# A change to a kernel

A Trainium2 kernel in raw Bass. Each change is traced through the code before it is run; then its result is given, and at the end why.

## The inputs

From the reference program:

~~~python
D_MODEL = 1024
BATCH = 1
SEQ = 512
DEPTH = 1
DEC_BATCH = 1
DEC_SEQ = 32
PAST_LEN = 512
CHUNK = 64
N_HEADS = 16
Q_LORA = 256
KV_LORA = 128
NOPE_DIM = 64
ROPE_DIM = 32
V_DIM = 64
QK_DIM = NOPE_DIM + ROPE_DIM
ROPE_THETA = 10000.0
Q_BLOCK = 128
LRU_WIDTH = D_MODEL
LRU_BLOCKS = 8
LRU_BLOCK_W = LRU_WIDTH // LRU_BLOCKS
LRU_CONV_W = 4
RG_C = 8.0
D_FF = 2816
FFN_CONV_W = 3
EPS = 1e-6
N_IN = Q_LORA + KV_LORA + ROPE_DIM + LRU_WIDTH + 2 * D_MODEL
IN_SPLITS = (Q_LORA,
             Q_LORA + KV_LORA,
             Q_LORA + KV_LORA + ROPE_DIM,
             Q_LORA + KV_LORA + ROPE_DIM + LRU_WIDTH,
             Q_LORA + KV_LORA + ROPE_DIM + LRU_WIDTH + D_MODEL)
kernel_name = 'hybrid_mla_rglru_convffn_stream_step'
~~~

The reference program's inputs, by name, type and shape:

~~~text
x_prompt: float32 [1, 512, 1024]
x_sample: float32 [1, 32, 1024]
cache_kv_latent: float32 [1, 1, 512, 128]
cache_k_rope: float32 [1, 1, 512, 32]
state_lru_h: float32 [1, 1, 1024]
state_lru_conv: float32 [1, 1, 3, 1024]
state_ffn_conv: float32 [1, 1, 2, 5632]
g_mix_norm: float32 [1, 1024]
w_in: float32 [1, 1024, 3488]
g_q_a: float32 [1, 256]
w_q_b: float32 [1, 256, 1536]
g_kv_a: float32 [1, 128]
w_kv_b: float32 [1, 128, 2048]
g_qn: float32 [1, 64]
g_qr: float32 [1, 32]
g_kn: float32 [1, 64]
g_kr: float32 [1, 32]
lru_conv_w: float32 [1, 4, 1024]
lru_conv_b: float32 [1, 1024]
w_rg: float32 [1, 8, 128, 128]
b_rg: float32 [1, 1024]
w_ig: float32 [1, 8, 128, 128]
b_ig: float32 [1, 1024]
lru_lambda: float32 [1, 1024]
w_out: float32 [1, 1024, 1024]
g_ffn_norm: float32 [1, 1024]
w_up: float32 [1, 1024, 5632]
ffn_conv_w: float32 [1, 3, 5632]
ffn_conv_b: float32 [1, 5632]
w_down: float32 [1, 2816, 1024]
~~~

## The kernel

This version passes the check below. Parts that the changes do not touch are left out, as marked.

~~~python
import numpy as np
import concourse.bass as bass
from concourse import mybir
from concourse.alu_op_type import AluOpType as ALU
F32 = mybir.dt.float32
F32R = mybir.dt.float32r
I32 = mybir.dt.int32
ACT = mybir.ActivationFunctionType
X = mybir.AxisListType.X
P = 128
D = 1024
KD = D // P
SEQ, DEC, PAST = 512, 32, 512
CHUNK = 64
NH, NOPE, ROPE, VD = 16, 64, 32, 64
QK = NOPE + ROPE
HR = ROPE // 2
# ... lines 18 to 26 left out
PAD = 4
S0 = SEQ + PAD
T = S0 + DEC
HT = T // 2
LEAD = 4
NK = SEQ + PAST + DEC
NKT = NK // P + 1
LASTP = P - DEC
NT = SEQ // P
TOK = [(i * P, 0, P) for i in range(NT)] + [(S0, LASTP, DEC)]
NTT = len(TOK)
V_GMIX, V_CW, V_CB, V_BR, V_BI, V_LAM, V_H0, V_CS, V_GFF, V_GQA = 0, 8, 40, 48, 56, 64, 72, 80, 104, 112
# ... lines 39 to 41 left out
V_ALL = V_N + 6 * NU
# ... lines 43 to 54 left out
NP_ = NH // 2
# ... lines 56 to 63 left out
        self.sem, self.n, self.term = sem, 0, 0
    def on(self, instruction, by=1):
        instruction.then_inc(self.sem, by)
        self.n += by
        return self.value()
    def value(self):
        return self.n + self.term if not isinstance(self.term, int) else self.n
# ... lines 71 to 84 left out
def layer(nc, i, c, o):
    from contextlib import ExitStack
    ctx = ExitStack()
    with ctx:
        base = 16512
        def at(name, shape, offset, dtype=F32):
            return nc.alloc_sbuf_tensor_at(name, shape, dtype, offset=base + offset)
        XB = KD * T * 4
        place = 0
        def fixed(name, shape, dtype=F32):
            nonlocal place
            n = int(np.prod(shape[1:])) * 4
            t = at(name, shape, place, dtype)
            place += -(-n // 32) * 32
            return t
        ident = fixed("ident", [P, P])
# ... lines 101 to 103 left out
        gkn = fixed("gkn", [P, 1])
        gqn = fixed("gqn", [P, 1])
        vec = fixed("vec", [P, V_ALL])
        zero = fixed("zero", [P, 4])
# ... lines 108 to 115 left out
        U = fixed("U", [P, KD, LEAD + T])
# ... lines 117 to 120 left out
        KT = fixed("KT", [P, 4, NK])
        qt_at = place
        QT = fixed("QT", [P, 4, T])
        xs = place
        xnh = fixed("xnh", [P, KD, T], F32R)
# ... lines 126 to 153 stand in the diff
        junk2 = at("junk2", [P, NTT, QL], zone)
        vrows = at("vrows", [P, 4, P], region + D * 4)
        dgx = at("dgx", [P, NTT, P], region + D * 4 + 4 * P * 4)
# ... lines 157 to 163 stand in the diff
        place = region
        x2h = fixed("x2h", [P, KD, T], F32R)
        x2l = fixed("x2l", [P, KD, T], F32R)
        assert region + 2 * XB <= kt_at - NK * 4
# ... lines 168 to 178 left out
        place = max(att_end, ffn_end)
        st = fixed("st", [P, 8, KD])
        st2 = fixed("st2", [P, 4, NU])
        ynat = at("ynat", [P, 2, 5, P], region)
        yT = at("yT", [P, 2, T], region + 2 * 5 * P * 4)
# ... lines 184 to 192 stand in the diff
            return PS[:, 3 + 2 * h, :]
        def rows(h):
            return slice(h * VD, (h + 1) * VD)
# ... lines 196 to 201 left out
        def sem(name):
            return ctx.enter_context(nc.semaphore(name))
# ... lines 204 to 212 left out
        s_free = sem("product_evacuated")
        s_dve, s_act, s_pool = sem("dve_step"), sem("act_step"), sem("pool_step")
        s_vecT, s_vec = sem("vectors_transposed"), sem("vectors_ready")
# ... lines 216 to 222 stand in the diff
        s_lt, s_lte, s_lta, s_rope4 = sem("latent_transposed"), sem("latent_columns"), sem("latent_columns_left"), sem("key_rope_copied")
        s_tap, s_uc, s_spe, s_sp = sem("conv_first_tap"), sem("conv_ready"), sem("exp_minus_lambda"), sem("softplus_ready")
# ... lines 225 to 230 stand in the diff
        s_kq, s_kqf = sem("kq_product"), sem("kq_evacuated")
        s_v, s_vf = sem("v_product"), sem("v_evacuated")
        s_kqs, s_kqm = sem("kq_squares"), sem("kq_mean")
        s_kn, s_qn, s_qr = sem("k_normed"), sem("q_normed"), sem("q_rotated")
        s_tr, s_trf = sem("kq_transposed"), sem("kq_columns")
# ... lines 236 to 258 left out
        def _(sp):
# ... lines 260 to 304 left out
            sp.wait_ge(s_lte, 5)
            sp.wait_ge(s_lta, 2)
            for s in range(4):
                if s:
                    sp.dma_start(KT[NOPE:QK, s, :], KT[NOPE:QK, 0, :]).then_inc(s_rope4, 16)
                sp.dma_start(KT[QK:QK + NT, s, :], c["kmask"]).then_inc(s_mask, 16)
            for t in range(I_IN + 11, I_G + 5):
# ... lines 312 to 320 stand in the diff
            for p in range(7):
# ... lines 322 to 348 left out
        def _(pool):
            step = Count(s_pool)
# ... lines 351 to 366 left out
            def store_latents():
# ... lines 368 to 372 left out
                pool.wait_ge(s_pool, step.value())
                nc.gpsimd.tensor_tensor(k1, krot[:, 0, :, :], krot[:, 1, :, :], ALU.subtract).then_inc(s_krr, 1)
                nc.gpsimd.tensor_tensor(k2, krot[:, 2, :, :], krot[:, 3, :, :], ALU.add).then_inc(s_krr, 1)
                pool.wait_ge(s_krr, 2)
                for c0, n, dst_p, dst_s in ((QL, KVL, o[2], o[7]), (QL + KVL, ROPE, o[3], o[8])):
                    pool.dma_start(dst_p[0, 0].rearrange("(t p) n -> p t n", p=P), nat[:, 0:NT, c0:c0 + n]).then_inc(s_lout, 16)
# ... lines 379 to 385 stand in the diff
                    for n, (a, b) in enumerate(((q1, cos), (q2, sin), (q1, sin), (q2, cos))):
                        step.on(nc.gpsimd.tensor_tensor(ro[:, n, :, h], a[:, :, h], b, ALU.mult))
                pool.wait_ge(s_pool, step.value())
# ... lines 389 to 392 left out
            def mix(p):
# ... lines 394 to 396 left out
                step.on(nc.gpsimd.tensor_tensor(o_p, o_p, sums[:, :], ALU.mult))
                pool.wait_ge(s_pool, step.value())
# ... lines 399 to 415 stand in the diff
            nc.gpsimd.memset(x2ss[:, :], 0.0).then_inc(s_x2z, 1)
            pool.wait_ge(s_x2z, 1)
            with pool.Fori(0, 2) as it:
                for r in range(4):
                    pool.wait_ge(s_x2q, it * 4 + (r + 1))
                    pool.wait_ge(s_ss2, it * 4 + r)
                    nc.gpsimd.tensor_tensor(x2ss[:, :], x2ss[:, :], sq2[:, r % 2, :], ALU.add).then_inc(s_ss2, 1)
# ... lines 423 to 449 left out
        def _(act):
            step = Count(s_act)
            def link(ins):
                act.wait_ge(s_act, step.on(ins))
# ... lines 454 to 489 left out
            for t in range(NTT):
# ... lines 491 to 494 left out
                nc.scalar.activation(nat[:, t, :], PS[:, 3 + t, 0:LAT], ACT.Copy, scale=small[:, 3, t:t + 1])
                nc.scalar.activation(junk2[:, t, :], PS[:, 3 + t, 0:QL], ACT.Square, scale=small[:, 3, t:t + 1],
                                     accum_out=small[:, 0, t:t + 1]).then_inc(s_nat, 1)
            split_hi(I_IN + 1, I_IN + 1, 32)
# ... lines 499 to 504 stand in the diff
                                     bias=vec[:, V_CB + n:V_CB + n + 1]).then_inc(s_tap, 1)
# ... lines 506 to 511 stand in the diff
                nc.scalar.activation(halves(tmp[:, n % 2, :]), PS[:, 6:8, 0:HT], ACT.Sigmoid, bias=vec[:, V_BI + n:V_BI + n + 1]).then_inc(s_lrui, 1)
# ... lines 513 to 518 stand in the diff
                act.wait_ge(s_lt, t + 3)
                bank = PS[:, 4 + t, :]
                for a in range(NQ):
                    nc.scalar.activation(cqT[:, a, c0:c0 + n], bank[:, a * P:a * P + n], ACT.Copy, scale=vec[:, V_GQA + a:V_GQA + a + 1])
                nc.scalar.activation(latT[:, c0:c0 + n], bank[:, 2 * P:2 * P + n], ACT.Copy)
                nc.scalar.activation(KT[NOPE:QK, 0, c0:c0 + n], bank[NOPE:QK, 3 * P:3 * P + n], ACT.Copy).then_inc(s_lta, 1)
            def lru_exp(n):
                a_n = U[:, n, LEAD:]
                act.wait_ge(s_lrut, n + 1)
                step.on(nc.scalar.activation(a_n, a_n, ACT.Exp, scale=la_s[:, n:n + 1]))
            def lru_square(n, value):
# ... lines 530 to 552 stand in the diff
                nc.scalar.activation(g_n, g_n, ACT.Tanh, scale=0.5).then_inc(s_gt, 1)
            def loaded(t):
                return 16 * (t // 4 + 1)
            def split_item(t):
# ... lines 557 to 587 stand in the diff
                tiles, p0 = (4, 0) if u < 2 else (1, LASTP)
                dst = V[p0:, q % 2, 4 * u:4 * u + tiles, 0:3:2, :]
                nc.scalar.activation(dst, PS[p0:, bank, 0:tiles * P].rearrange("p (t h n) -> p t h n", h=2, n=VD), ACT.Copy).then_inc(s_vf, 1)
# ... lines 591 to 601 left out
            def probs_columns(p, n):
# ... lines 603 to 607 left out
                nc.scalar.activation(PT[:, b, 0:w], PS[:, 6 + b, 0:w], ACT.Copy).then_inc(s_ptf, 1)
            def head_sums(p, h):
# ... lines 610 to 612 left out
                nc.scalar.activation(sums[rows(h), 0:SEQ], values_bank(h)[rows(1 - h), :], ACT.Copy).then_inc(s_sum, 1)
            def mixed_hi(m):
                act.wait_ge(s_mix, m + 1)
# ... lines 616 to 621 stand in the diff
                    if n < 8:
# ... lines 623 to 633 left out
                    if n == 5 and p < 7:
# ... lines 635 to 640 stand in the diff
                            squares_queries(p + 2)
                    if n == 6:
                        if following:
                            evacuate_v(p + 1, 0, 1)
# ... lines 645 to 656 left out
            for g, (kind, n) in enumerate(FIRST[:10]):
# ... lines 658 to 663 left out
                if kind != "U":
                    act.wait_ge(s_free, g + 1)
# ... lines 666 to 685 stand in the diff
                evacuate_kq(1, u, 4 + u)
            split_item(I_IN + 13)
            act.wait_ge(s_free, 12)
            gate_tanh(gate("B", 1))
# ... lines 690 to 698 stand in the diff
                attend(p)
            mixed_hi(7)
            with act.Fori(0, 2) as it:
                for r in range(4):
                    m = it * 4 + r
                    act.wait_ge(s_ss2, it * 4 + (r - 1) if r else it * 3)
                    act.wait_ge(s_free, it * 4 + (G_OUT + r + 1))
                    x_m = one(xT, m, slice(None))[:, 0]
                    nc.scalar.activation(one(x2h, m, slice(None))[:, 0], x_m, ACT.Copy,
                                         scale=vec[:, bass.ds(it * 4 + (V_GFF + r), 1)]).then_inc(s_xh, 1)
# ... lines 709 to 741 left out
        def _(dve):
            step = Count(s_dve)
            tt, ts, stt = nc.vector.tensor_tensor, nc.vector.tensor_scalar, nc.vector.scalar_tensor_tensor
            def link(ins):
                dve.wait_ge(s_dve, step.on(ins))
# ... lines 747 to 787 left out
            e, q, q2, acc, mxl_ = (small[:, 4 + n // 4, 8 * (n % 4):8 * (n % 4) + 8] for n in range(5))
# ... lines 789 to 813 left out
            def latent_tile(t):
# ... lines 815 to 817 left out
                stt(nat[:, t, QL + KVL:], nat[:, t, QL + KVL:], rs[2], bc[:, KVL + QK:], ALU.mult, ALU.mult).then_inc(s_nn, 1)
            def conv(n):
                u_n, c_n = U[:, n, :], uc(n)
                w = [vec[:, V_CW + 8 * j + n:V_CW + 8 * j + n + 1] for j in range(4)]
# ... lines 822 to 838 stand in the diff
                dve.wait_ge(s_iu, n + 1)
                tt(uc(n), th(n), uc(n), ALU.mult).then_inc(s_bt, 1)
            def gated_input(n):
                dve.wait_ge(s_lrui, n + 1)
                tt(uc(n), tmp[:, n % 2, :], uc(n), ALU.mult).then_inc(s_iu, 1)
            def past_columns():
                dve.wait_ge(s_lt, 1)
                nc.vector.tensor_copy(latT[:, SEQ:SEQ + PAST], PS[:, 4, :]).then_inc(s_lte, 1)
# ... lines 847 to 860 left out
            def key_sums(q):
                dve.wait_ge(s_kqs, q * 2 + 1)
                nc.vector.tensor_reduce(small[:, 0, 0:NKH], sq3, X, ALU.add).then_inc(s_kqm, 1)
            def query_sums(q):
                dve.wait_ge(s_kqs, q * 2 + 2)
                nc.vector.tensor_reduce(small[:, 0, NKH:NKH + NQH], sq4[:, :, 0:NOPE], X, ALU.add)
                link(nc.vector.tensor_reduce(small[:, 0, NKH + NQH:NKH + 2 * NQH], sq4[:, :, NOPE:], X, ALU.add))
                ts(small[:, 0, 0:NKH + NQH], small[:, 0, 0:NKH + NQH], 1.0 / NOPE, EPS, ALU.mult, ALU.add)
                ts(small[:, 0, NKH + NQH:NKH + 2 * NQH], small[:, 0, NKH + NQH:NKH + 2 * NQH], 1.0 / ROPE, EPS,
                   ALU.mult, ALU.add).then_inc(s_kqm, 1)
            def inverse_roots(q):
# ... lines 872 to 882 stand in the diff
                tt(qn3[:, :, 0:NOPE], qn3[:, :, 0:NOPE], y[:, NKH:NKH + NQH].to_broadcast([P, NQH, NOPE]), ALU.mult).then_inc(s_qn, 1)
            def columns(q, v, bank):
                par, bank = q % 2, PS[:, bank, :]
                dve.wait_ge(s_tr, q * 5 + (v + 1))
                if v < 3:
                    k0, c0, n = (v * 512, 0, 512) if v < 2 else (SEQ + PAST, LASTP, DEC)
                    for h in range(2):
                        ins = ts(KT[0:NOPE, 2 * par + h, k0:k0 + n], bank[h * NOPE:(h + 1) * NOPE, c0:c0 + n],
                                 gkn[h * NOPE:(h + 1) * NOPE, :], None, ALU.mult)
                        if v == 2:
                            ins = nc.vector.tensor_copy(QT[0:QK, 2 * par + h, S0:], bank[0:QK, P + h * DEC:P + (h + 1) * DEC])
                else:
                    ins = nc.vector.tensor_copy(QT[0:QK, 2 * par + v - 3, 0:SEQ], bank[0:QK, :])
                ins.then_inc(s_trf, 1)
# ... lines 897 to 925 left out
            def gated_sample(p):
                dve.wait_ge(s_pv, 9 * p + 9)
                for h in range(2):
                    bank = PS[:, 6 + p % 2, SEQ - R2 + h * DEC:SEQ - R2 + (h + 1) * DEC]
                    g_p = gate("A", p)[rows(h), S0:]
                    stt(g_p, g_p, 1.0, bank[rows(h), :], ALU.add, ALU.mult)
                    last = nc.vector.tensor_copy(sums[rows(h), S0:], bank[rows(1 - h), :])
# ... lines 933 to 938 stand in the diff
                cols = slice(j * HT, (j + 1) * HT)
# ... lines 940 to 947 left out
            def attend(p):
                kq, following = p + 2 < NP_, p + 1 < NP_
                gate_items = fills(p)
                for n in range(9):
# ... lines 952 to 955 left out
                    elif following:
# ... lines 957 to 969 stand in the diff
                    if n == 2 and p == 0:
                        normalise_queries(1)
# ... lines 972 to 979 left out
                    if n == 4:
# ... lines 981 to 983 left out
                        if 1 <= p <= 5:
# ... lines 985 to 990 stand in the diff
                    if n == 7:
# ... lines 992 to 1013 left out
            def evacuate_first(g):
                kind, n = FIRST[g]
                dve.wait_ge(s_used, I_IN + g + 1)
                dst = U[:, n, LEAD:] if kind == "U" else gate(kind, n)
# ... lines 1018 to 1024 left out
            for g in range(9):
# ... lines 1026 to 1038 left out
                    gated_input(g - 4)
                if kind == "U":
# ... lines 1041 to 1092 stand in the diff
            sums_inverse(7, 1)
            dve.wait_ge(s_ri, NP_)
            o_p, h_p = gate("A", 7), U[:, 7, LEAD:]
            dve.wait_ge(s_o, 3 * NP_)
            link(tt(o_p, o_p, sums[:, :], ALU.mult))
            dve.wait_ge(s_hb, NP_)
            tt(h_p, h_p, o_p, ALU.add).then_inc(s_mix, 1)
# ... lines 1100 to 1115 left out
            with Loop(dve, NU // 4, [(step, 16)]) as it:
                for r in range(4):
                    j, is_value = divmod(r, 2)
                    u_r = upx[:, r, :]
                    dst = uct[:, 2 * is_value + j, :]
# ... lines 1121 to 1134 left out
                    tail = u_r[:, LEAD + T - 72:].rearrange("p (a b) -> p a b", b=36)[:, :, 34:36]
# ... lines 1136 to 1148 left out
        def _(pe):
# ... lines 1150 to 1246 left out
            def transpose_kq(q, v, bank):
                par, bank = q % 2, PS[:, bank, :]
                if v == 0:
                    pe.wait_ge(s_kn, q + 1)
                if v == 2:
                    pe.wait_ge(s_qr, q + 1)
# ... lines 1253 to 1267 stand in the diff
                    pe.wait_ge(s_wv[q % 2], 32 * (q // 2) + 32)
                for a in range(TILES[u]):
                    t = 4 * u + a
                    k0 = t * P if t < NKT - 1 else NK - P
                    last = mm(PS[:, bank, a * P:(a + 1) * P], latT[:, k0:k0 + P], wkv[:, q % 2, 1, :], start=True, stop=True)
                last.then_inc(s_v, 1)
# ... lines 1274 to 1281 left out
            def scores(p, n):
                h, t = divmod(n, 4)
                if p or n >= 2:
# ... lines 1285 to 1291 stand in the diff
                       start=True, stop=True).then_inc(s_s, 1)
                else:
# ... lines 1294 to 1312 left out
            def values(p, n):
                h, t = divmod(n, 4)
                par, b = p % 2, (n + p) % 2
# ... lines 1316 to 1321 stand in the diff
                if n < 8:
                    for a in range(t + 1):
                        last = mm(values_bank(h)[:, t * P:(t + 1) * P], V[:, par, a, h:h + 2, :].rearrange("p h n -> p (h n)"),
                                  PT[:, b, a * P:(a + 1) * P], start=(a == 0), stop=(a == t))
                else:
                    for h in range(2):
                        dst = PS[:, 6 + b, SEQ - R2 + h * DEC:SEQ - R2 + (h + 1) * DEC]
# ... lines 1329 to 1333 left out
            def attend(p):
                kq, following = p + 2 < NP_, p + 1 < NP_
                gate_items = fills(p)
                first, second = gate_items[0] if gate_items else 0, gate_items[1] if len(gate_items) == 2 else 0
                for n in range(9):
# ... lines 1339 to 1350 left out
                    if kq and n in (1, 2):
                        for u in (2 * n, 2 * n + 1):
                            pe.wait_ge(s_kqf, 6 * (p + 2) + u - 1)
                            keys_queries(p + 2, u, u % 2)
                    if following and n == 3:
                        for v in range(2):
                            if kq:
                                pe.wait_ge(s_kqf, 6 * (p + 2) + 5 + v)
# ... lines 1359 to 1380 stand in the diff
                        gate_half(second, 1)
                if following:
                    for u in (1, 2):
# ... lines 1384 to 1390 stand in the diff
                values(p, 8)
            pe.wait_ge(s_rs, 1)
            for g, (kind, n) in enumerate(FIRST):
                if g == 1:
                    pe.wait_ge(s_nat, 1)
                if g >= 2:
                    pe.wait_ge(s_free, g - 1)
# ... lines 1398 to 1418 left out
                if g == 9:
# ... lines 1420 to 1424 left out
                    for u in (4, 5):
                        pe.wait_ge(s_kqf, u - 3)
# ... lines 1427 to 1430 left out
                keys_queries(1, u, 4 + u)
# ... lines 1432 to 1450 stand in the diff
                for k in range(k0, k0 + nk):
                    pe.wait_ge(s_ml, k + 1)
                    cols = slice(k * P, (k + 1) * P)
                    for w, x, first in ((hi, mxh, True), (hi, mxl, False), (lo, mxh, False)):
                        for j in range(2):
                            last = mm(PS[:, 2 * r + j, 0:HT], w[:, r, cols], x[:, k, j * HT:(j + 1) * HT],
# ... lines 1457 to 1463 stand in the diff
                    pe.wait_ge(s_o, 3 * NP_ - 2)
                    pe.wait_ge(s_sum, 2 * NP_ - 1)
# ... lines 1466 to 1483 left out
            def y_transpose(m):
# ... lines 1485 to 1490 left out
                for t, (c0, _, n) in enumerate(TOK):
                    dst = PS[0:n, 4 + 2 * s, t * P:(t + 1) * P] if t < NT else PS[0:n, 5 + 2 * s, 0:P]
# ... lines 1493 to 1522 left out
    kmask, qmask = np.zeros((NT, NK), np.float32), np.zeros((NT, T), np.float32)
# ... lines 1524 to 1527 left out
def kernel(**inputs):
# ... lines 1529 to 1534 left out
    for name in _INS:
        a = _np.ascontiguousarray(inputs[name])
        arrays[f"in_{name}_dram"] = a
        ins[name] = nc.dram_tensor(f"in_{name}_dram", a.shape, _mybir.dt.from_np(a.dtype), kind="ExternalInput").ap()
# ... lines 1539 to 1541 left out
    for n, shape in enumerate(_OUTS):
        outs.append(nc.dram_tensor(f"out_{n}_dram", shape, _mybir.dt.float32, kind="ExternalOutput").ap())
# ... lines 1544 to 1546 left out
~~~

## The check

Each version is built for the chip and then run in the instruction-level simulator with its race detector on. The run must end, and the outputs must be finite and agree with the reference within bounds. A version can fail by a data race, a semaphore race, a deadlock, NaN or inf, wrong values, a read of memory that it has not written, or a refusal by the build. The simulator fills memory that was never written with NaN and refuses most reads of bytes that still belong to an earlier tile.

## Change 1, to the kernel above

~~~diff
--- before.py
+++ after.py
@@ -126,28 +126,33 @@
         xnl = fixed("xnl", [P, KD, T], F32R)
         sums = fixed("sums", [P, T])
         zone = place
-        Kn = fixed("Kn", [P, 2, NKT, 2, NOPE])
-        Qn = fixed("Qn", [P, 2, NTT, 2, QK])
-        place = zone + 2 * 4 * T * 4
+        Kn, Qn, kq_at = [], [], []
+        for s in range(2):
+            kq_at.append(place)
+            Kn.append(fixed(f"Kn{s}", [P, NKT, 2, NOPE]))
+            Qn.append(fixed(f"Qn{s}", [P, NTT, 2, QK]))
         wq = fixed("wq", [P, 2, NQ, 2 * QK])
         wkv = fixed("wkv", [P, 2, 2, 2 * NOPE])
         lru_at = place
         kqs = fixed("kqs", [P, NKT * 2 * NOPE])
         rot = at("rot", [P, 4, NTT * 2, HR], lru_at)
+        v_at = place
         V = fixed("V", [P, 2, NKT, 3, VD])
+        p_at = place
         Pn = fixed("Pn", [P, 3, SEQ])
         PT = fixed("PT", [P, 2, SEQ])
         att_end = place
-        place = zone
-        th0 = fixed("th0", [P, 4, T])
-        uc0 = fixed("uc0", [P, 4, T])
-        place = att_end - (2 * T + 4 * 2 * P + 2 * 4 * T) * 4
-        assert lru_at + NKT * 2 * NOPE * 4 <= place + T * 4
-        tmp = fixed("tmp", [P, 2, T])
-        lruw = fixed("lruw", [P, 4, 2, P])
-        th1 = fixed("th1", [P, 4, T])
-        uc1 = fixed("uc1", [P, 4, T])
-        assert place <= att_end
+        TB = -(-T * 4 // 32) * 32
+        v1_at = v_at + NKT * 3 * VD * 4
+        uc_at = [v1_at, v1_at + TB, lru_at, kq_at[1], v_at, v_at + TB]
+        th_at = [v1_at + 2 * TB, None, lru_at + TB, kq_at[1] + TB, kq_at[1] + 2 * TB, v_at + 2 * TB]
+        assert lru_at + 2 * TB <= v_at and kq_at[1] + 3 * TB <= kq_at[1] + (NKT * 2 * NOPE + NTT * 2 * QK) * 4
+        assert v_at + 3 * TB <= v1_at and v1_at + 3 * TB <= p_at and p_at + 2 * T * 4 + 4 * 2 * P * 4 <= att_end
+        ucs = [at(f"uc{s}", [P, T], uc_at[s]) for s in range(6)]
+        a2 = at("a2", [P, 4, T], qt_at)
+        ths = [a2[:, 3, :] if th_at[s] is None else at(f"th{s}", [P, T], th_at[s]) for s in range(6)]
+        tmp = at("tmp", [P, 2, T], p_at)
+        lruw = at("lruw", [P, 4, 2, P], p_at + 2 * T * 4)
         assert region + D * 4 + 4 * P * 4 + NTT * P * 4 <= region + KD * (LEAD + T) * 4
         xnat = at("xnat", [P, NTT, D], zone)
         junk = at("junk", [P, D], region)
@@ -157,7 +162,6 @@
         nat = at("nat", [P, NTT, LAT], qt_at)
         past = at("past", [P, PAST // P, KVL + ROPE], kt_at + 3 * NK * 4)
         krot = at("krot", [P, 4, NTT, HR], kt_at + 2 * NK * 4)
-        a2 = at("a2", [P, 4, T], qt_at)
         lsq = at("lsq", [P, NTT, KVL + ROPE], zone + NTT * QL * 4)
         mxh = at("mxh", [P, KD, T], xs, F32R)
         mxl = at("mxl", [P, KD, T], xs + XB, F32R)
@@ -184,9 +188,9 @@
         assert base + place <= 229368, base + place
         PS = ctx.enter_context(nc.psum_tensor("PS", [P, 8, 512], F32))
         def th(n):
-            return (th0, th1)[n // 4][:, n % 4, :]
+            return ths[n % 6][:, :]
         def uc(n):
-            return (uc0, uc1)[n // 4][:, n % 4, :]
+            return ucs[n % 6][:, :]
         def gate(kind, m):
             return gates[:, m % 3, "AB".index(kind), :]
         def values_bank(h):
@@ -216,7 +220,7 @@
         s_xTd, s_xTa, s_xTv = sem("x_transposed"), sem("xT_left_half"), sem("xT_right_half")
         s_ss, s_ms, s_rsg = sem("sums_of_squares"), sem("mean_squares"), sem("rsqrt_guess")
         s_rsn, s_rsb, s_rs = sem("x_rms_inverse"), sem("x_rms_spread"), sem("x_rms_ready")
-        s_mask, s_cpre = sem("masks_in"), sem("cleared_first")
+        s_mask, s_mask1, s_cpre = sem("masks_in"), sem("second_masks_in"), sem("cleared_first")
         s_xh, s_xl = sem("x_hi"), sem("x_lo")
         s_nat = sem("latent_evacuated")
         s_latp, s_nn, s_krr = sem("latent_products"), sem("latent_normed"), sem("key_rotated")
@@ -225,6 +229,8 @@
         s_lru, s_lrui, s_lrut, s_iu = sem("lru_gates"), sem("lru_gates_read"), sem("lru_tanh"), sem("lru_gated_input")
         s_a2, s_m2, s_mult, s_bt = sem("lru_a2"), sem("lru_m2"), sem("lru_mult"), sem("lru_b")
         s_rec, s_ends = sem("recurrence_done"), sem("last_states_kept")
+        s_tail, s_cut, s_h0 = sem("conv_tail_kept"), sem("sample_decay_cleared"), sem("sample_state_set")
+        s_tra, s_vones = sem("first_columns_left"), sem("value_ones")
         s_gp, s_gf, s_gt = sem("gate_half_product"), sem("gate_half_evacuated"), sem("gate_tanh")
         s_stT, s_stc = sem("states_transposed"), sem("states_copied")
         s_clear = sem("cleared")
@@ -312,9 +318,12 @@
                 w_in_item(t)
             sp.wait_ge(s_m2, KD)
             sp.wait_ge(s_lout, 64)
-            for s in range(4):
+            for s in range(2):
                 sp.dma_start(QT[QK:QK + NT, s, :], c["qmask"]).then_inc(s_mask, 16)
             key_query_weights(2)
+            sp.wait_ge(s_bt, KD)
+            for s in range(2, 4):
+                sp.dma_start(QT[QK:QK + NT, s, :], c["qmask"]).then_inc(s_mask1, 16)
             w_in_item(I_G + 5)
             key_query_weights(3)
             value_weights(2)
@@ -379,7 +388,7 @@
                     pool.dma_start(dst_s[0, 0], nat[LASTP:P, NT, c0:c0 + n]).then_inc(s_lout, 16)
             store_latents()
             def rotate(q):
-                q1, q2 = Qn[:, q % 2, :, :, NOPE:NOPE + HR], Qn[:, q % 2, :, :, NOPE + HR:]
+                q1, q2 = Qn[q % 2][:, :, :, NOPE:NOPE + HR], Qn[q % 2][:, :, :, NOPE + HR:]
                 ro = rot[:, :, :, :].rearrange("p f (t h) n -> p f t h n", h=2)
                 pool.wait_ge(s_qn, q + 1)
                 for h in range(2):
@@ -399,17 +408,44 @@
                 pool.wait_ge(s_hb, p + 1)
                 nc.gpsimd.tensor_tensor(h_p, h_p, o_p, ALU.add).then_inc(s_mix, 1)
             pool.wait_ge(s_lout, 64)
+            def conv_tail(n):
+                pool.wait_ge(s_free, n + 3)
+                tail = U[:, n, LEAD + T - 72:].rearrange("p (a b) -> p a b", b=36)[:, :, 33:36]
+                nc.gpsimd.tensor_copy(st[:, 2:8, n].rearrange("p (a b) -> p a b", a=2), tail).then_inc(s_tail, 1)
+            def sample_starts(n):
+                pool.wait_ge(s_a2, n + 1)
+                step.on(nc.gpsimd.memset(U[:, n, LEAD + S0 - 1:LEAD + S0], 0.0))
+                pool.wait_ge(s_bt, n + 1)
+                nc.gpsimd.tensor_copy(uc(n)[:, S0 - 1:S0], vec[:, V_H0 + n:V_H0 + n + 1]).then_inc(s_h0, 1)
+            def value_ones(s):
+                nc.gpsimd.memset(V[:, s, :, 1, :], 1.0).then_inc(s_vones, 1)
+                pool.wait_ge(s_vones, s + 1)
+                nc.gpsimd.memset(V[0:LASTP, s, NKT - 1, :, :], 0.0).then_inc(s_clear, 1)
             for n in range(4):
+                conv_tail(n)
                 pool.wait_ge(s_lrui, n + 1)
                 lru_weights(n + 4)
+            conv_tail(4)
+            sample_starts(0)
+            sample_starts(1)
+            conv_tail(5)
+            sample_starts(2)
+            conv_tail(6)
+            conv_tail(7)
+            sample_starts(3)
+            sample_starts(4)
             rotate(0)
-            pool.wait_ge(s_rec, KD)
-            nc.gpsimd.memset(V[:, :, :, 1, :], 1.0).then_inc(s_clear, 1)
-            pool.wait_ge(s_clear, 1)
-            nc.gpsimd.memset(V[0:LASTP, :, NKT - 1, :, :], 0.0).then_inc(s_clear, 1)
+            sample_starts(5)
+            pool.wait_ge(s_rec, 6)
+            value_ones(0)
             for p in range(NP_):
                 if p + 1 < NP_:
                     rotate(p + 1)
+                if p == 0:
+                    sample_starts(6)
+                    sample_starts(7)
+                    pool.wait_ge(s_rec, KD)
+                    value_ones(1)
                 if p:
                     mix(p - 1)
             pool.wait_ge(s_ml, KD)
@@ -499,6 +535,8 @@
             def first_tap(g, n):
                 u_n = U[:, n, :]
                 act.wait_ge(s_free, g + 1)
+                if n >= 6:
+                    act.wait_ge(s_rec, n - 5)
                 link(nc.scalar.activation(u_n[:, LEAD + S0 - 3:LEAD + S0], vec[:, V_CS:V_CS + 24].rearrange("p (j m) -> p m j", j=3)[:, n, :],
                                           ACT.Copy))
                 nc.scalar.activation(uc(n), u_n[:, 1:1 + T], ACT.Identity, scale=vec[:, V_CW + n:V_CW + n + 1],
@@ -506,6 +544,7 @@
             def lru_gates(n):
                 u_n = U[:, n, LEAD:]
                 act.wait_ge(s_lru, n + 1)
+                act.wait_ge(s_tail, n + 1)
                 step.on(nc.scalar.activation(halves(u_n), PS[:, 4:6, 0:HT], ACT.Sigmoid, bias=vec[:, V_BR + n:V_BR + n + 1]))
                 if n >= 2:
                     act.wait_ge(s_iu, n - 1)
@@ -513,6 +552,8 @@
                 act.wait_ge(s_act, step.value())
                 if n == 0:
                     act.wait_ge(s_sp, 1)
+                if n >= 6:
+                    act.wait_ge(s_bt, n - 5)
                 nc.scalar.activation(th(n), u_n, ACT.Tanh, scale=la_s[:, n:n + 1]).then_inc(s_lrut, 1)
             def latent_columns(t):
                 c0, _, n = TOK[t]
@@ -530,23 +571,22 @@
                 act.wait_ge(s_act, value)
                 if n == 0:
                     act.wait_ge(s_lout, 64)
-                if n >= 4:
-                    act.wait_ge(s_m2, n - 3)
-                nc.scalar.activation(a2[:, n % 4, :], U[:, n, LEAD:], ACT.Square).then_inc(s_a2, 1)
-            def lru_exps(half):
-                n = 4 * half
-                for q in range(n, n + 4):
+                if n >= 3:
+                    act.wait_ge(s_m2, n - 2)
+                nc.scalar.activation(a2[:, n % 3, :], U[:, n, LEAD:], ACT.Square).then_inc(s_a2, 1)
+            def lru_exps(first, end):
+                for q in range(first, end):
                     lru_exp(q)
-                    if q > n:
+                    if q > first:
                         lru_square(q - 1, step.value() - 1)
-                lru_square(n + 3, step.value())
-            def last_states(half):
-                act.wait_ge(s_rec, 4 * half + 4)
-                blocks = slice(4 * half, 4 * half + 4)
+                lru_square(end - 1, step.value())
+            def last_states():
+                act.wait_ge(s_rec, KD)
+                blocks = slice(0, KD)
                 ends = U[:, blocks, LEAD + T - 72:].rearrange("p n (a b) -> p n a b", b=36)[:, :, :, 35]
                 nc.scalar.activation(st[:, 0:2, blocks].rearrange("p a n -> p n a"), ends, ACT.Copy).then_inc(s_ends, 1)
-            def lru_mults(half):
-                for n in range(4 * half, 4 * half + 4):
+            def lru_mults(first, end):
+                for n in range(first, end):
                     act.wait_ge(s_m2, n + 1)
                     nc.scalar.activation(th(n), th(n), ACT.Sqrt, scale=-1.0).then_inc(s_mult, 1)
             def gate_tanh(g_n):
@@ -557,31 +597,36 @@
                 split_hi(t, t, loaded(t))
             def evacuate_kq(q, u, bank):
                 act.wait_ge(s_kq, q * 6 + (u + 1))
+                if u == 0 and q == 1:
+                    act.wait_ge(s_rec, 4)
+                    act.wait_ge(s_bt, 5)
                 if u == 0 and q >= 2:
                     act.wait_ge(s_tr, q * 5 - 5)
                 tiles = TILES[u]
                 if u < 3:
-                    dst = Kn[:, q % 2, 4 * u:4 * u + tiles, :, :].rearrange("p t h n -> p (t h n)")
+                    dst = Kn[q % 2][:, 4 * u:4 * u + tiles, :, :].rearrange("p t h n -> p (t h n)")
                     nc.scalar.activation(dst, PS[:, bank, 0:tiles * P], ACT.Copy).then_inc(s_kqf, 1)
                 else:
                     t0 = 2 * (u - 3)
-                    dst = Qn[:, q % 2, t0:t0 + tiles, :, :].rearrange("p t h n -> p (t h n)")
+                    dst = Qn[q % 2][:, t0:t0 + tiles, :, :].rearrange("p t h n -> p (t h n)")
                     nc.scalar.activation(dst, PS[:, bank, 0:tiles * 2 * QK], ACT.Copy).then_inc(s_kqf, 1)
             def squares_keys(q):
-                kn3 = Kn[:, q % 2, :, :, :].rearrange("p t h n -> p (t h n)")
+                kn3 = Kn[q % 2][:, :, :, :].rearrange("p t h n -> p (t h n)")
                 act.wait_ge(s_kqf, q * 6 + 3)
                 if q == 0:
-                    act.wait_ge(s_iu, KD - 1)
+                    act.wait_ge(s_rec, 3)
                 else:
                     act.wait_ge(s_kqm, q * 2)
                     act.wait_ge(s_qr, q)
                 nc.scalar.activation(kqs[:, :], kn3, ACT.Square).then_inc(s_kqs, 1)
             def squares_queries(q):
-                qn3 = Qn[:, q % 2, :, :, :].rearrange("p t h n -> p (t h n)")
+                qn3 = Qn[q % 2][:, :, :, :].rearrange("p t h n -> p (t h n)")
                 act.wait_ge(s_kqf, q * 6 + 6)
                 act.wait_ge(s_kqm, q * 2 + 1)
                 nc.scalar.activation(kqs[:, 0:NTT * 2 * QK], qn3, ACT.Square).then_inc(s_kqs, 1)
             def evacuate_v(q, u, bank):
+                if u == 0 and q < 2:
+                    act.wait_ge(s_rec, 6 + 2 * q)
                 if u == 0 and q >= 2:
                     act.wait_ge(s_pv, q * 9 - 9)
                 act.wait_ge(s_v, q * 3 + (u + 1))
@@ -616,6 +661,17 @@
                 if m == 0:
                     act.wait_ge(s_used, I_OUT)
                 nc.scalar.activation(mxh[:, m, :], U[:, m, LEAD:], ACT.Copy, scale=0.5).then_inc(s_mh, 1)
+            def columns_left(v, bank):
+                bank = PS[:, bank, :]
+                act.wait_ge(s_tr, v + 1)
+                if v == 1:
+                    for h in range(2):
+                        last = nc.scalar.activation(KT[0:NOPE, h, SEQ:SEQ + PAST], bank[h * NOPE:(h + 1) * NOPE, :], ACT.Copy,
+                                                    scale=gkn[h * NOPE:(h + 1) * NOPE, :])
+                else:
+                    act.wait_ge(s_m2, KD)
+                    last = nc.scalar.activation(QT[0:QK, 0, 0:SEQ], bank[0:QK, :], ACT.Copy)
+                last.then_inc(s_tra, 1)
             def attend(p):
                 kq, following = p + 2 < NP_, p + 1 < NP_
                 for n in range(9):
@@ -635,6 +691,8 @@
                         split_item(18 + 2 * p if p < 5 else 23 + p)
                     if n == 5 and kq:
                         squares_keys(p + 2)
+                    if p == 0 and n == 6:
+                        last_states()
                     if n == 7:
                         head_sums(p, 0)
                         if kq:
@@ -666,20 +724,22 @@
                     gate_tanh(gate(kind, n))
                 if g >= 3:
                     lru_gates(g - 3)
+                if g == 5:
+                    lru_exps(0, 3)
                 if g == 6:
-                    lru_exps(0)
-                if g == 7:
-                    lru_mults(0)
-            act.wait_ge(s_rec, 4)
+                    lru_mults(0, 3)
+                if g == 8:
+                    lru_exps(3, 6)
+                if g == 9:
+                    lru_mults(3, 6)
             for u in range(6):
                 evacuate_kq(0, u, (0, 1, 2, 3, 0, 1)[u])
             squares_keys(0)
             lru_gates(7)
             squares_queries(0)
-            last_states(0)
-            lru_exps(1)
+            lru_exps(6, 8)
             split_item(I_IN + 12)
-            lru_mults(1)
+            lru_mults(6, 8)
             act.wait_ge(s_free, 11)
             gate_tanh(gate("A", 1))
             for u in range(4):
@@ -690,9 +750,10 @@
             for u in range(4, 6):
                 evacuate_kq(1, u, u - 4)
             squares_keys(1)
-            last_states(1)
+            columns_left(1, 5)
+            columns_left(3, 7)
             for u in range(3):
-                evacuate_v(0, u, (0, 1, 5)[u])
+                evacuate_v(0, u, (0, 1, 7)[u])
             exps(0, 0)
             squares_queries(1)
             for p in range(NP_):
@@ -822,17 +883,13 @@
                 dve.wait_ge(s_tap, n + 1)
                 for j in (1, 2):
                     link(stt(c_n, u_n[:, 1 + j:1 + j + T], w[j], c_n, ALU.mult, ALU.add))
-                step.on(stt(c_n, u_n[:, 4:4 + T], w[3], c_n, ALU.mult, ALU.add))
-                tail = u_n[:, LEAD + T - 72:].rearrange("p (a b) -> p a b", b=36)[:, :, 33:36]
-                nc.vector.tensor_copy(st[:, 2:8, n].rearrange("p (a b) -> p a b", a=2), tail).then_inc(s_uc, 1)
+                stt(c_n, u_n[:, 4:4 + T], w[3], c_n, ALU.mult, ALU.add).then_inc(s_uc, 1)
             def lru_m2(n):
                 dve.wait_ge(s_a2, n + 1)
-                stt(th(n), a2[:, n % 4, :], 1.0, th(n), ALU.add, ALU.mult).then_inc(s_m2, 1)
+                stt(th(n), a2[:, n % 3, :], 1.0, th(n), ALU.add, ALU.mult).then_inc(s_m2, 1)
             def recurrence(n):
                 a_n = U[:, n, LEAD:]
-                dve.wait_ge(s_bt, n + 1)
-                step.on(nc.vector.tensor_copy(a_n[:, S0 - 1:S0], zero[:, 0:1]))
-                link(nc.vector.tensor_copy(uc(n)[:, S0 - 1:S0], vec[:, V_H0 + n:V_H0 + n + 1]))
+                dve.wait_ge(s_h0, n + 1)
                 nc.vector.tensor_tensor_scan(a_n, a_n, uc(n), 0.0, ALU.mult, ALU.add).then_inc(s_rec, 1)
             def lru_input(n):
                 dve.wait_ge(s_mult, n + 1)
@@ -872,11 +929,11 @@
                 dve.wait_ge(s_kqm, q * 2 + 2)
                 rsqrt(small[:, 1, 0:38], small[:, 0, 0:38], small[:, 2, 0:38])
             def normalise_keys(q):
-                kn3 = Kn[:, q % 2, :, :, :].rearrange("p t h n -> p (t h) n")
+                kn3 = Kn[q % 2][:, :, :, :].rearrange("p t h n -> p (t h) n")
                 y = small[:, 1, :].unsqueeze(2)
                 tt(kn3, kn3, y[:, 0:NKH].to_broadcast([P, NKH, NOPE]), ALU.mult).then_inc(s_kn, 1)
             def normalise_queries(q):
-                qn3 = Qn[:, q % 2, :, :, :].rearrange("p t h n -> p (t h) n")
+                qn3 = Qn[q % 2][:, :, :, :].rearrange("p t h n -> p (t h) n")
                 y = small[:, 1, :].unsqueeze(2)
                 link(tt(qn3[:, :, NOPE:], qn3[:, :, NOPE:], y[:, NKH + NQH:NKH + 2 * NQH].to_broadcast([P, NQH, ROPE]), ALU.mult))
                 tt(qn3[:, :, NOPE:], qn3[:, :, NOPE:], bc[:, KVL + NOPE:KVL + QK].unsqueeze(1).to_broadcast([P, NQH, ROPE]), ALU.mult)
@@ -933,6 +990,7 @@
                 last.then_inc(s_o, 1)
             def gated_recurrence(p):
                 h_p = U[:, p, LEAD:]
+                dve.wait_ge(s_ends, 1)
                 dve.wait_ge(s_gt, gate_count("B", p))
                 stt(h_p, gate("B", p), 1.0, h_p, ALU.add, ALU.mult).then_inc(s_hb, 1)
             def sums_inverse(p, j):
@@ -957,13 +1015,12 @@
                         row_max(p + 1, n - 7)
                     if n == 0:
                         if p == 0:
-                            key_sums(1)
+                            query_sums(1)
+                            inverse_roots(1)
                         elif following:
                             normalise_keys(p + 1)
                     if n == 1:
                         if p == 0:
-                            query_sums(1)
-                            inverse_roots(1)
                             normalise_keys(1)
                         elif following:
                             normalise_queries(p + 1)
@@ -985,6 +1042,12 @@
                             split_item(17 + 2 * p)
                         if following:
                             gate_half(gate_items[0], 1)
+                    if n == 4 and p == 0:
+                        lru_input(6)
+                        lru_input(7)
+                        recurrence(6)
+                    if n == 5 and p == 0:
+                        recurrence(7)
                     if n == 5 and following:
                         columns(p + 1, 2, 0)
                         columns(p + 1, 3, 1)
@@ -1041,52 +1104,49 @@
                     conv(n)
                 if g:
                     split_item(I_IN + g + 2)
+                if g == 6:
+                    for q in range(3):
+                        lru_m2(q)
                 if g == 7:
-                    for q in range(4):
-                        lru_m2(q)
+                    lru_input(0)
+                    lru_input(1)
+                    recurrence(0)
                 if g == 8:
-                    for q in range(2):
-                        lru_input(q)
-                        recurrence(q)
+                    lru_input(2)
+                    recurrence(1)
+                    recurrence(2)
             evacuate_first(9)
             gated_input(5)
             conv(7)
-            for q in range(2, 4):
-                lru_input(q)
-                recurrence(q)
+            for q in range(3, 6):
+                lru_m2(q)
             split_item(I_IN + 11)
             gated_input(6)
+            lru_input(3)
             key_sums(0)
+            recurrence(3)
+            lru_input(4)
             gated_input(7)
             query_sums(0)
             inverse_roots(0)
-            lru_m2(4)
-            lru_m2(5)
             normalise_keys(0)
+            normalise_queries(0)
+            recurrence(4)
             lru_m2(6)
             lru_m2(7)
-            normalise_queries(0)
+            lru_input(5)
             evacuate_first(10)
             split_item(I_IN + 12)
-            lru_input(4)
-            recurrence(4)
+            recurrence(5)
             evacuate_first(11)
-            lru_input(5)
-            recurrence(5)
             dve.wait_ge(s_rope4, 48)
-            columns(0, 0, 2)
-            columns(0, 1, 3)
-            lru_input(6)
-            recurrence(6)
-            columns(0, 2, 2)
-            columns(0, 3, 3)
-            columns(0, 4, 2)
-            lru_input(7)
-            recurrence(7)
+            columns(0, 0, 4)
+            columns(0, 2, 6)
             split_item(I_IN + 13)
+            columns(0, 4, 3)
+            key_sums(1)
             row_max(0, 0)
             row_max(0, 1)
-            dve.wait_ge(s_ends, 2)
             for p in range(NP_):
                 attend(p)
             sums_inverse(7, 0)
@@ -1253,15 +1313,15 @@
                 if v < 2:
                     for a in range(4):
                         last = nc.tensor.transpose(bank[:, a * P:(a + 1) * P],
-                                                   Kn[:, par, 4 * v + a, :, :].rearrange("p h n -> p (h n)"), ident[:, :])
+                                                   Kn[par][:, 4 * v + a, :, :].rearrange("p h n -> p (h n)"), ident[:, :])
                 elif v == 2:
-                    nc.tensor.transpose(bank[:, 0:P], Kn[:, par, NKT - 1, :, :].rearrange("p h n -> p (h n)"), ident[:, :])
+                    nc.tensor.transpose(bank[:, 0:P], Kn[par][:, NKT - 1, :, :].rearrange("p h n -> p (h n)"), ident[:, :])
                     for h in range(2):
-                        last = nc.tensor.transpose(bank[0:QK, P + h * DEC:P + (h + 1) * DEC], Qn[LASTP:, par, NT, h, :],
+                        last = nc.tensor.transpose(bank[0:QK, P + h * DEC:P + (h + 1) * DEC], Qn[par][LASTP:, NT, h, :],
                                                    ident[LASTP:, LASTP:])
                 else:
                     for a in range(4):
-                        last = nc.tensor.transpose(bank[0:QK, a * P:(a + 1) * P], Qn[:, par, a, v - 3, :], ident[:, :])
+                        last = nc.tensor.transpose(bank[0:QK, a * P:(a + 1) * P], Qn[par][:, a, v - 3, :], ident[:, :])
                 last.then_inc(s_tr, 1)
             def values_in(q, u, bank):
                 if u == 0:
@@ -1285,7 +1345,9 @@
                     pe.wait_ge(s_e, p * 9 + n - 1)
                 par, bank = p % 2, score_bank(p, n)
                 if n == 0:
-                    pe.wait_ge(s_trf, p * 5 + 5)
+                    pe.wait_ge(s_trf, p * 5 + 3)
+                if n == 0 and p == 1:
+                    pe.wait_ge(s_mask1, 32)
                 if n < 8:
                     w = width(n)
                     mm(bank[:, 0:w], QT[0:QK + NT, 2 * par + h, t * P:(t + 1) * P], KT[0:QK + NT, 2 * par + h, 0:w],
@@ -1316,6 +1378,8 @@
                 pe.wait_ge(s_ptf, p * 9 + (n + 1))
                 if n == 0:
                     pe.wait_ge(s_vf, p * 3 + 3)
+                if n == 0 and p == 1:
+                    pe.wait_ge(s_clear, 2)
                 if n in (0, 4) and p:
                     pe.wait_ge(s_o, 3 * p - 2 + h)
                     pe.wait_ge(s_sum, 2 * p - 1 + h)
@@ -1359,22 +1423,22 @@
                             else:
                                 pe.wait_ge(s_vf, 3 * p + 2 + v)
                             transpose_kq(p + 1, v, v)
-                        pe.wait_ge(s_trf, 5 * (p + 1) + 1)
+                        pe.wait_ge(s_trf, 5 * p + 4)
                         gate_half(first, 0)
                     if following and n == 4:
-                        pe.wait_ge(s_trf, 5 * (p + 1) + 2)
+                        pe.wait_ge(s_trf, 5 * (p + 1))
                         gate_half(first, 1)
                     if following and n == 5:
                         for v in (2, 3):
                             pe.wait_ge(s_gf, 2 * (first - I_G) + v - 1)
                             transpose_kq(p + 1, v, v % 2)
                     if following and n == 6:
-                        pe.wait_ge(s_trf, 5 * (p + 1) + 3)
+                        pe.wait_ge(s_trf, 5 * (p + 1) + 1)
                         transpose_kq(p + 1, 4, 0)
-                        pe.wait_ge(s_trf, 5 * (p + 1) + 4)
+                        pe.wait_ge(s_trf, 5 * (p + 1) + 2)
                         values_in(p + 1, 0, 1)
                     if second and n == 7:
-                        pe.wait_ge(s_trf, 5 * (p + 1) + 5)
+                        pe.wait_ge(s_trf, 5 * (p + 1) + 3)
                         gate_half(second, 0)
                     if second and n == 8:
                         pe.wait_ge(s_vf, 3 * (p + 1) + 1)
@@ -1384,7 +1448,7 @@
                         if second:
                             pe.wait_ge(s_gf, 2 * (second - I_G) + u)
                         elif u == 1:
-                            pe.wait_ge(s_trf, 5 * (p + 1) + 5)
+                            pe.wait_ge(s_trf, 5 * (p + 1) + 3)
                         else:
                             pe.wait_ge(s_vf, 3 * (p + 1) + 1)
                         values_in(p + 1, u, (u + 1) % 2)
@@ -1432,19 +1496,21 @@
             pe.wait_ge(s_free, 11)
             for u in (4, 5):
                 keys_queries(1, u, u - 4)
+            for v in range(4):
+                pe.wait_ge(s_kqf, 7 + v)
+                transpose_kq(0, v, 4 + v)
             pe.wait_ge(s_free, NF)
-            for v in range(5):
-                if v >= 2:
-                    pe.wait_ge(s_trf, v - 1)
-                transpose_kq(0, v, 2 + v % 2)
-            pe.wait_ge(s_kqf, 12)
-            for u in range(3):
-                values_in(0, u, (0, 1, 5)[u])
+            transpose_kq(0, 4, 3)
+            for u in range(2):
+                pe.wait_ge(s_kqf, 11 + u)
+                values_in(0, u, u)
+            pe.wait_ge(s_tra, 2)
+            values_in(0, 2, 7)
             pe.wait_ge(s_rope4, 48)
-            pe.wait_ge(s_mask, 16 * 8)
+            pe.wait_ge(s_mask, 16 * 6)
             scores(0, 0)
             scores(0, 1)
-            pe.wait_ge(s_clear, 2)
+            pe.wait_ge(s_clear, 1)
             for p in range(NP_):
                 attend(p)
             def output_product(r, k0, nk):
@@ -1457,7 +1523,7 @@
                                       start=(k == 0 and first), stop=(k == KD - 1 and w is lo))
                 return last
             pe.wait_ge(s_vf, 3 * NP_)
-            pe.wait_ge(s_trf, 5 * NP_)
+            pe.wait_ge(s_trf, 5 * NP_ - 2)
             for r in range(2):
                 if r:
                     pe.wait_ge(s_e, 9 * NP_)
~~~

### Trace

1. Hunks in order.
 - Layout: Kn/Qn split per slot; six uc/th slots over V, kqs and Kn1/Qn1; th1 is `a2[:, 3, :]`; tmp/lruw over Pn/PT.
 - th/uc become modulo 6; semaphores s_mask1, s_tail, s_cut, s_h0, s_tra, s_vones are added.
 - SP: qmask split into slots 0,1 and 2,3.
 - Pool: conv_tail, sample_starts, value_ones.
 - ACT: new waits, a2 modulo 3, lru groups 0-2, 3-5, 6-7, columns_left, one last_states, V bank 7.
 - DVE: recurrences reordered, 6 and 7 moved into attend(0), key_sums(1) earlier.
 - PE: transposes of pair 0 in banks 4-7 and 3; s_trf thresholds lowered by 2; s_clear split.

2. Layout bytes. T=548, so TB=2208. Kn slot 9*2*64*4=4608, Qn slot 5*2*96*4=3840, together 8448; 3*TB=6624 fits. kqs 4608 holds 2*TB=4416. Half of V is 6912 and holds 6624. tmp 4384 plus lruw 4096 is 8480, within Pn+PT 10240. All asserts hold. att_end shrinks by 640, so no growth. lsq ends at zone+8320, below kq_at[1]=zone+8448.

3. Does th1 in a2[3] destroy nat? QT spans 8768 bytes; a2[3] is 6576..8768, and nat tile 4 is 6656..8320. lru_gates(1) runs at g=4, before the lout wait in lru_square(0). But lru_gates waits `s_tail` n+1, and Pool reaches conv_tail only after `pool.wait_ge(s_lout, 64)`, which is all four stores. The PE transposes of nat lie in omitted lines; lru_gates waits s_lru, so nothing printed contradicts the order.

4. Slot reuse. n=6 takes uc0/th0, n=7 uc1/th1. first_tap(6) waits s_rec 1, first_tap(7) s_rec 2; Tanh of 6 waits s_bt 1, of 7 s_bt 2. s_bt, s_rec, s_m2 and s_iu are raised in ascending n. a2 modulo 3: n=3 waits s_m2 1, n=7 waits s_m2 5, slot 1 last read by n=4. Correct.

5. Overlay exits.
 - kqs: squares_keys(0) waits s_rec 3, covering uc2 and th2.
 - Kn1/Qn1: evacuate_kq(1,0) waits s_rec 4 (uc3) and s_bt 5 (th3, th4).
 - V slot 0: s_rec 6 (uc4, uc5, th5); slot 1: s_rec 8, on both ACT and Pool.
 - Pn: exps follow row_max, which DVE issues after gated_input(7).
 - QT slot 3 (th7): mask1 waits s_bt 8; columns(1,2) on DVE at n=5 follows recurrence(7), which waits s_h0 8, raised by Pool after its wait for s_bt 8.

6. Is there a cycle in the first loop? ACT g=5 squares 0-2; DVE g=6 m2; ACT g=6 mults; DVE g=7 inputs 0,1 raise s_bt 2; Pool, past conv_tail(4) (s_free 7), does sample_starts(0) and (1); recurrence(0) waits s_h0 1. ACT g=8 needs s_rec 1 and s_tail 6, and conv_tail(5) follows sample_starts(1): satisfied. DVE g=8 recurrence(2) needs s_h0 3, from sample_starts(2) after conv_tail(5), s_free 8: satisfied. ACT g=9 needs s_rec 2 and s_tail 7: satisfied.

7. After the loop: lru_m2(3..5) has a2 6 from ACT g=8. recurrence(3) and (4) need s_h0 4 and 5, before rotate(0) in Pool order. rotate(0) needs s_qn 1, which DVE raises before recurrence(4). recurrence(5) needs s_h0 6 after rotate(0). ACT lru_gates(7) needs s_tail 8, issued before sample_starts(3). No cycle.

8. Attend(0): Pool rotate(1) needs s_qn 2 (DVE n=2), then sample_starts(6) needs s_bt 7 from DVE n=4; recurrence(6) follows both inputs, recurrence(7) is at n=5; last_states on ACT at n=6 needs s_rec 8. SP stalls at s_bt 8 but has already issued items up to I_G+4 and key_query_weights(2). gated_recurrence waits s_ends 1; its call place is omitted, as is any other s_ends wait (the total falls from 2 to 1). No printed line contradicts either.

9. sample_starts signals s_h0 only from the second Pool instruction; the memset of U counts on s_pool. Does the scan see the zero? Each core does its share in order, and the Trainium skill (GPSIMD Engine Reference) says a core starts the next instruction after finishing its share and completion means all eight cores' writes drained. Both instructions cover the same partitions, so s_h0 implies the memset. The memset follows s_a2, so ACT's Exp and Square are done.

10. conv_tail tokens: LEAD+509..511 and LEAD+545..547; first_tap writes LEAD+513..515, disjoint. The Sigmoid overwrite waits s_tail. Evacuation of U n is g=n+2, hence s_free n+3.

11. PSUM at the start of attention. Bank 4+v is freed by evacuate_kq(1,v), s_kqf 7+v; bank 3 by s_free 12. values_in banks 0,1 wait s_kqf 11,12; bank 7 waits s_tra 2, after ACT read it. Bank 5 too is covered by s_tra 2, banks 3, 4, 6 by s_trf 3 in scores(0,0). Bank 7's later probability transposes depend on exps that ACT issues after evacuate_v.

12. Counts. s_trf for pair 0 is 3, so pair p starts at 5p-2: 5p+4, 5p+5, 5(p+1)+1..+3 and 5*NP_-2 agree. s_mask: 4*16+2*16=96=16*6; s_mask1 32. s_clear 1 after slot 0's zeros, 2 before values(1,0). columns_left(1) writes KT 512..1023 and (3) QT slot 0, after s_m2 8; both are legal ACT reads of PSUM into SBUF.

13. key_sums(1) waits s_kqs 3, raised by squares_keys(1) before columns_left; query_sums(1) at n=0 waits s_kqs 4, behind exps(0,0), whose row_max is already issued. It closes.

14. Forecast: no fault is found. The riskiest access is th1 over nat's last tile, closed by s_tail behind `pool.wait_ge(s_lout, 64)`; the residue is the omitted users of s_ends and the omitted call place of gated_recurrence. A pass is expected.

Verdict before the run: it passes the check (chance of passing: 77 in 100).

### Result

The version passed the check.

## Why change 1 passed

A near version deadlocked:

~~~text
DeadlockException: Deadlock detected!
simulate(): machine quiescent with 46 timeline(s) still parked — deadlock:
  core 0 I-1080: parked on SemWait { wait: SyncWait { sync_type: semaphore, id: 166, ant_name: Some("lru_m2"), wait_mode: sem_ge_imm, wait_value: Some(7), wait_reg: None }, receive_overhead_ns: 8 }
  core 0 I-204: parked on SemWait { wait: SyncWait { sync_type: semaphore, id: 127, ant_name: Some("w_lo_done"), wait_mode: sem_ge_imm, wait_value: Some(17), wait_reg: None }, receive_overhead_ns: 0 }
[cut]
~~~

From that version to this one:

~~~diff
--- before.py
+++ after.py
@@ -433,7 +433,8 @@
             conv_tail(6)
             conv_tail(7)
+            sample_starts(3)
+            sample_starts(4)
             rotate(0)
-            for n in range(3, 6):
-                sample_starts(n)
+            sample_starts(5)
             pool.wait_ge(s_rec, 6)
             value_ones(0)
~~~

The tightest place is the Pool order around `rotate(0)`. It waits `pool.wait_ge(s_qn, q + 1)`, raised by DVE's `normalise_queries(0)`. On DVE, `recurrence(3)` comes before that call and now begins with `dve.wait_ge(s_h0, n + 1)`, so it needs s_h0 at 4. Only `sample_starts(3)` supplies the fourth increment. This version issues `sample_starts(3)` and `sample_starts(4)` before `rotate(0)`. Their own needs, s_a2 and s_bt up to 5, come from ACT and from `lru_input(3)` and `lru_input(4)`. Those inputs stand before `normalise_queries(0)` on DVE, and `lru_input(4)` would itself be stuck behind a blocked `recurrence(3)`.

The near version ran `rotate(0)` first and 3 to 5 after it: Pool waited for s_qn 1, DVE for s_h0 4, each behind the other. The message prints a consequence, a wait for `lru_m2` at 7, which fits `lru_mults(6, 8)` on ACT: `lru_m2(6)` lies behind `recurrence(3)`. The two parked heads of the cycle are likely in the cut part. The Trainium skill (the page on PSUM) says that the ScalarE, VectorE and GpSimdE queues are strict FIFO, so each of these queues stops at its first unmet wait. Strictly only `sample_starts(3)` must precede `rotate(0)`, since `recurrence(4)` follows `normalise_queries(0)`; that order alone was not run.

On a chip. No chip run of this version is shown, and a pass in the simulator leaves that open.

The trace in hindsight. The forecast was right. Step 7 decided it: "recurrence(3) and (4) need s_h0 4 and 5, before rotate(0) in Pool order", with s_qn 1 as the return edge. It left unsaid that `recurrence(3)` precedes `normalise_queries(0)` on DVE, the half that makes the order necessary, and step 14 ranked the th1 overlay as riskier. Steps 3 and 8 rested on left-out lines (the transposes of `nat`, the call place of `gated_recurrence`, other waits on s_ends), and step 10 on the left-out order of `FIRST`. The pass settles those doubts for the simulator only.

To carry over. When work moves from one in-order engine to another, list every wait on both queues and check that a call like `rotate(0)`, which waits for the first engine, does not stand ahead of an increment that engine needs earlier.
